# A change to a kernel

A Trainium2 kernel in Tile for eight cores. Each change is traced through the code before it is run; then its result is given, and at the end why.

## The inputs

From the reference program:

~~~python
D_MODEL = 2048
BATCH = 1
SEQ = 256
DEPTH = 2
N_MEM = 256
NUM_MIXERS = 2
N_A = (DEPTH + 1) // 2
N_B = DEPTH // 2
MIX_WIDTH = (3 * D_MODEL) // 4
XA_HEADS = 4
XA_WIDTH = D_MODEL - MIX_WIDTH
XA_DIM = XA_WIDTH // XA_HEADS
HGRN_HEAD_DIM = 128
HGRN_HEADS = MIX_WIDTH // HGRN_HEAD_DIM
GLA_HEADS = 4
GLA_KEY_WIDTH = MIX_WIDTH // 2
GLA_DK = GLA_KEY_WIDTH // GLA_HEADS
GLA_DV = MIX_WIDTH // GLA_HEADS
GLA_GATE_RANK = 16
GLA_GATE_NORMALIZER = 16.0
CHUNK = 64
D_FF = ((8 * D_MODEL // 3 + 255) // 256) * 256
EPS = 1e-6
HGRN_IN = 4 * MIX_WIDTH + XA_WIDTH
GLA_IN = 2 * GLA_KEY_WIDTH + 2 * MIX_WIDTH + GLA_GATE_RANK + XA_WIDTH
kernel_name = "hgrn2_gla_interleaved_memxattn_trunk"
_drawn_inputs = setup_float32
def setup_float32(seed: int = 0) -> dict:
    key = jax.random.key(0)
    ks = jax.random.split(key, 20)
    f32 = jnp.float32
    def nrm(k, shape, scale):
        return jax.random.normal(k, shape, f32) * scale
    def gain(k, shape):
        return 1.0 + 0.02 * jax.random.normal(k, shape, f32)
    return {
        "x": jax.random.normal(ks[0], (BATCH, SEQ, D_MODEL), f32),
        "mem": jax.random.normal(ks[1], (BATCH, N_MEM, D_MODEL), f32),
        "norm_mix": gain(ks[2], (DEPTH, D_MODEL)),
        "norm_ffn": gain(ks[3], (DEPTH, D_MODEL)),
        "norm_mem": gain(ks[4], (D_MODEL,)),
        "norm_final": gain(ks[5], (D_MODEL,)),
        "hgrn_w_in": nrm(ks[6], (N_A, D_MODEL, HGRN_IN), D_MODEL ** -0.5),
        "hgrn_lb_logits": nrm(ks[7], (N_A, MIX_WIDTH), 0.5),
        "hgrn_onorm": gain(ks[8], (N_A, HGRN_HEAD_DIM)),
        "gla_w_in": nrm(ks[9], (N_B, D_MODEL, GLA_IN), D_MODEL ** -0.5),
        "gla_w_gk": nrm(ks[10], (N_B, GLA_GATE_RANK, GLA_KEY_WIDTH), GLA_GATE_RANK ** -0.5),
        "gla_b_gk": nrm(ks[11], (N_B, GLA_KEY_WIDTH), 0.01),
        "gla_onorm": gain(ks[12], (N_B, GLA_DV)),
        "w_mem_kv": nrm(ks[13], (DEPTH, D_MODEL, 2 * XA_WIDTH), D_MODEL ** -0.5),
        "w_out": nrm(ks[14], (DEPTH, D_MODEL, D_MODEL), D_MODEL ** -0.5),
        "w_gate_up": nrm(ks[15], (DEPTH, D_MODEL, 2 * D_FF), D_MODEL ** -0.5),
        "w_down": nrm(ks[16], (DEPTH, D_FF, D_MODEL), D_FF ** -0.5),
    }
def setup_float32(seed=0):
    import zlib
    import numpy as np
    out = dict(_drawn_inputs(seed))
    spreads = {}
    factors = {'norm_ffn': 2.727,
     'norm_mem': 8.0,
     'norm_final': 7.528,
     'hgrn_onorm': 4.132,
     'gla_b_gk': 25.355,
     'gla_onorm': 40.937}
    for name, (base, spread) in spreads.items():
        noise = np.random.default_rng([zlib.crc32(name.encode()), seed]).standard_normal(out[name].shape)
        drawn = base * np.exp(spread * noise) if base else spread * noise
        out[name] = __import__('jax').numpy.asarray(drawn.astype(out[name].dtype))
    for name, factor in factors.items():
        out[name] = (out[name] * factor).astype(out[name].dtype)
    return out
def setup_inputs():
    return {k: jnp.asarray(v).astype(jnp.bfloat16) for k, v in setup_float32(0).items()}
~~~

## The kernel

This version passes the check below. Parts that the changes do not touch are left out, as marked.

~~~python
import concourse.bass as bass
from concourse import mybir
from concourse.masks import make_identity
BF = mybir.dt.bfloat16
F32 = mybir.dt.float32
ALU = mybir.AluOpType
AF = mybir.ActivationFunctionType
AX = mybir.AxisListType.X
D = 2048
T = 128
KT = 16
MIXW = 1536
FF = 704
EPS = 1e-6
ALL = [list(range(8))]
PIECE = 1024
HOP = 140
class Op:
    def __init__(self, eng, name, fn, args, kw):
        self.eng, self.fn, self.args, self.kw, self.ready = eng, fn, args, kw, None
        if "out" in kw:
            outs, rest = [kw["out"]], list(args)
# ... lines 23 to 47 left out
def span(a):
    name, sz = a.tensor.name, 4 if a.dtype == F32 else 2
    if not isinstance(a.offset, int):
        return name, 0, 1 << 30
    lo = a.offset % a.ap[0][0] if a.ap[0][0] else a.offset
    return name, lo * sz, (lo + sum(st * (n - 1) for st, n in a.ap[1:]) + 1) * sz
class Token:
    count = 0
    def __init__(self):
        Token.count += 1
        self.tensor, self.name = self, f"token{Token.count}"
class Eng:
    def __init__(self, obj, eng):
        self.obj, self.eng = obj, eng
    def __getattr__(self, name):
        fn = getattr(self.obj, name)
        return lambda *a, **k: Op(self.eng, name, fn, a, k)
class Alloc:
    def __init__(self, tag, shape, name, dt=F32, reserve=0):
        self.tag, self.shape, self.name, self.dt, self.reserve = tag, shape, name, dt, reserve
class Sched:
    def __init__(self, psum):
        self.psum, self.live, self.freed = psum, {t: 0 for t in psum}, {t: [0] for t in psum}
        self.tag, self.free_at, self.wr, self.rd, self.ev, self.th, self.n = {}, {}, {}, {}, {}, [], 0
        self.free_at["DMA"], self.now = 1000, 0
        self.depth = 1060 * 1024
        self.cols, self.sent, self.wait = {}, {}, {}
    def load(self, o, n, small):
        t0 = max(self.free_at["DMA"], self.now + 1300)
        t = t0 + n / 333 * (2 if small else 1)
        self.free_at["DMA"] = t
        nm, lo, hi = span(o)
        self.wr.setdefault(nm, []).append((lo, hi, t + 900, "DMA"))
    def fire(self, name):
        self.ev[name] = self.now
    def spawn(self, prio, gen):
        self.n += 1
        th = {"p": prio, "n": self.n, "g": gen, "t": self.now, "x": None}
        self.step(th, None, True)
    def release(self, ap):
        nm = ap.tensor.name
        tag = self.tag.pop(nm)
        self.live[tag] -= 1
        self.freed[tag].append(max([r[2] for r in self.rd.get(nm, [])] + [r[2] for r in self.wr.get(nm, [])] + [0]))
    def step(self, th, val, first=False):
        try:
            x = next(th["g"]) if first else th["g"].send(val)
        except StopIteration:
            if not first:
                self.th.remove(th)
            return
        th["x"] = x
        if first:
            self.th.append(th)
    def ready(self, op, t):
        for nm, lo, hi in op.src:
            for a, b, e, g in self.wr.get(nm, ()):
                if a < hi and lo < b:
                    t = max(t, e + (HOP if g != op.eng else 0))
        for nm, lo, hi in op.outs:
            for rec in (self.wr, self.rd):
                for a, b, e, g in rec.get(nm, ()):
                    if a < hi and lo < b and g != op.eng:
                        t = max(t, e + HOP)
        return t
# ... lines 113 to 147 left out
    def run(self):
        while self.th:
# ... lines 150 to 169 left out
            elif isinstance(x, Alloc):
                pool, k = self.psum[x.tag]
                ap = pool.tile(x.shape, x.dt, name=x.name, tag=x.tag) if pool else Token()
# ... lines 173 to 190 left out
def input_shard_spec():
    return {}
def kernel(tc, ins, outs):
# ... lines 194 to 204 left out
    with ExitStack() as es:
        cst = es.enter_context(tc.tile_pool(name="cst", bufs=1))
        wp = es.enter_context(tc.tile_pool(name="wp", bufs=1))
        rp = es.enter_context(tc.tile_pool(name="rp", bufs=1))
        ap_ = es.enter_context(tc.tile_pool(name="act", bufs=1))
        pmm = es.enter_context(tc.tile_pool(name="pmm", bufs=5, space=bass.MemoryType.PSUM))
        psm = es.enter_context(tc.tile_pool(name="psm", bufs=3, space=bass.MemoryType.PSUM))
        wdmas = []
        def wdma(o, i):
# ... lines 214 to 220 left out
            for d, z in reversed(wdmas):
                tot += z
                if tot > S.depth and d is not ins_:
                    tc.add_manual_dep(ins_.ins, d.ins.name,
# ... lines 225 to 228 left out
        def act_t(shape, dt, tag, bufs=1):
            return ap_.tile(shape, dt, name=tag, tag=tag, bufs=bufs)
        WAIT = {'Q00': 1123, 'X10': 2694, 'X00': 1026, 'P00': 1144, 'Q01': 769, 'P10': 2519, 'Q10': 431, 'P01': 1344, 'Q02': 687, 'X01': 1037, 'X11': 2231, 'Q11': 1670, 'KVB0': 2393, 'P02': 887, 'Q03': 700, 'P11': 1171, 'Q12': 1237, 'P03': 370, 'Q04': 370, 'X02': 868, 'X12': 540, 'Q13': 370}
        S = Sched({"mm": (pmm, 5), "sm": (psm, 3), "fx": (None, 2)})
        S.wait = WAIT
        mm = Eng(nc.tensor, "PE").matmul
        tr = Eng(nc.tensor, "PE").transpose
        V, A, G = Eng(nc.vector, "DVE"), Eng(nc.scalar, "ACT"), Eng(nc.gpsimd, "POOL")
        def after(ns, op):
            op.late = ns
            return op
        def bc(ap, axis, n):
            u = ap.unsqueeze(axis)
            s = list(u.shape)
            s[axis] = n
            return u.to_broadcast(s)
        xh = []
        for h in range(2):
            t = wp.tile([128, D], BF, name=f"x{h}", tag=f"gu{h}")
# ... lines 248 to 254 left out
        vec = cst.tile([33, 128], BF, name="vec")
# ... lines 256 to 260 left out
        vec2 = cst.tile([12, 128], BF, name="vec2")
        nc.gpsimd.memset(vec2[:], 0.0)
        xo = cst.tile([128, 2, 256], BF, name="xo")
# ... lines 264 to 272 left out
        idf = cst.tile([128, 128], F32, name="idf")
        make_identity(nc, idf[:])
        idb = cst.tile([128, 128], BF, name="idb")
        nc.vector.tensor_copy(idb[:], idf[:])
        onf = cst.tile([128, 128], F32, name="onf")
        nc.gpsimd.memset(onf[:], 1.0)
        onb = cst.tile([128, 128], BF, name="onb")
        nc.gpsimd.memset(onb[:], 1.0)
        epst = cst.tile([128, 1], F32, name="epst")
        nc.gpsimd.memset(epst[:], EPS)
        one1 = cst.tile([128, 1], F32, name="one1")
        nc.gpsimd.memset(one1[:], 1.0)
        reg = cst.tile([128, 8], BF, name="reg")
        nc.gpsimd.memset(reg[:], 0.0)
        reg2 = cst.tile([128, 1], BF, name="reg2")
        nc.vector.tensor_copy(reg2[:], reg[:, bass.ds(par, 1)])
        regp = psm.tile([128, 512], F32, name="regp", tag="sm")
        nc.tensor.matmul(regp[0:8, 0:1], lhsT=reg[:], rhs=reg[:, bass.ds(part, 1)], start=True, stop=True)
        S.warm = lambda o, first: nc.tensor.matmul(o, lhsT=idb[:, 0:o.shape[0]], rhs=onb[:], start=first, stop=first,
                                                   skip_group_check=not first)
        msk = cst.tile([128, 128], F32, name="msk")
# ... lines 294 to 297 left out
        def W(o, i):
            op = Op("SP", "load", wdma, (o, i), {})
            op.src, op.outs, op.cost = [], [], 0
            op.ready = S.free_at["DMA"] - 3200
            return op
        def now(gen):
            try:
                while True:
                    op = next(gen)
                    op.fn(*op.args)
                    if len(wdmas) > 12 and small:
                        o_, i_ = small.pop()
                        nc.sync.dma_start(out=o_, in_=i_)
                        S.load(o_, 40000, False)
            except StopIteration as e:
                return e.value
        def load_win(key, tag, col, width, src, splits=2):
            parts = []
            n = KT // splits
            for s in range(splits):
                t = wp.tile([128, n, width], BF, name=f"{key}_{s}", tag=tag[s] if isinstance(tag, tuple) else f"{tag}_{s}")
# ... lines 319 to 328 left out
        def load_w0(nm, off):
            w0[nm] = now(load_win("w0" + nm, "win" + nm, bass.ds(c0 + off, 256), 256, hin))
# ... lines 331 to 333 left out
        memr = wp.tile([64, D], BF, name="memr", tag="gu2")
# ... lines 335 to 338 left out
        wk0 = wp.tile([128, KT, 256], BF, name="wk0", tag="dn1")
        memT = wp.tile([128, KT, 64], BF, name="memT", tag="dnx")
        memf = wp.tile([128, KT, 64], F32, name="memf", tag="gu7")
        mscr = wp.tile([64, D], BF, name="mscr", tag="gu3")
        memL = wp.tile([128, KT, 64], BF, name="memL", tag="gu4")
        def load_mat(o, src, col):
            for k0 in range(0, KT, 4):
                yield W(o[:, k0:k0 + 4], src[k0 * 128:(k0 + 4) * 128, col].rearrange("(k p) c -> p k c", p=128))
        wk, wv = [lambda k, lo: wk0[:, k, lo:lo + 128]], []
        def load_kv(l):
            kv = ins["w_mem_kv"][l]
            if l == 0:
                yield from load_mat(wk0, kv, bass.ds(pair * 256, 256))
            else:
                f = yield from load_win("wk1", ("gu0", "gu1"), bass.ds(pair * 256, 256), 256, kv)
                wk.append(lambda k, lo: f(k, lo, lo + 128))
            g = yield from load_win(f"wv{l}", ("gu5", "gu6") if l == 0 else ("gu2", "gu3"), bass.ds(pair * 256 + 512, 256), 256, kv)
            wv.append(lambda k, lo: g(k, lo, lo + 128))
# ... lines 357 to 359 left out
        vc = cst.tile([128, 33], F32, name="vc")
        vc2 = cst.tile([128, 12], F32, name="vc2")
        def vecs():
            ps = yield Alloc("sm", [128, 512], "pvec")
            pv_ = ps.bitcast(BF)[:, 0:33]
            yield tr(pv_, vec[:], idb[0:33, 0:33])
            yield V.tensor_copy(vc[:], pv_)
            S.release(ps)
            S.fire("vc")
# ... lines 369 to 382 left out
        def gain_T(src, col, hi, lo, done, pr):
            n = [0]
            def low(ps0, ps, g):
                tf = act_t([128, 8, T], F32, "asrc", 2)
                ks = slice(g * 8, g * 8 + 8)
                for k in range(8):
                    yield A.activation(tf[:, k], ps[:, k], AF.Copy, scale=vc[:, col + g * 8 + k:col + g * 8 + k + 1])
                S.release(ps0)
                yield G.tensor_tensor(lo[:, ks, :], tf[:], hi[:, ks, :], ALU.subtract)
                n[0] += 1
                if n[0] == 2:
                    S.fire(done + "lo")
            yield "vc"
            for g in range(2):
# ... lines 397 to 401 left out
                yield V.tensor_tensor(hi[:, ks, :], ps, bc(vc[:, col + g * 8:col + g * 8 + 8], 2, T), ALU.mult)
                S.spawn(pr, low(ps0, ps, g))
            S.fire(done)
        xT, rt0, rb0, hres = [None] * 2, [None] * 2, [None] * 2, [None] * 2
        rt0t = cst.tile([128, 2], F32, name="rt0t")
        xT2 = wp.tile([128, 2, KT, T], BF, name="xT2", tag="dn0")
        xL2 = wp.tile([128, 2, KT, T], BF, name="xL2", tag="wo")
        def xrs(h):
            ss = act_t([128, 1], F32, f"ssx{h}")
            yield A.activation(xL2[:, h].rearrange("p k t -> p (k t)"), xh[h][:], AF.Square, accum_out=ss[:])
            S.fire(f"xsq{h}")
            rt0[h], rb0[h] = yield from rs_from_tok(ss[:], f"rs{h}", rt=rt0t[:, h:h + 1])
            S.fire(f"rs0{h}")
        def xprep(h):
            xT[h] = xT2[:, h]
            yield f"xsq{h}"
            yield from gain_T(xh[h], 0, xT[h], xL2[:, h], f"xT{h}", 12)
        def late():
            yield "q01"
            ps = yield Alloc("sm", [128, 512], "pvec2")
            pv2 = ps.bitcast(BF)[:, 0:12]
            yield tr(pv2, vec2[:], idb[0:12, 0:12])
            yield V.tensor_copy(vc2[:], pv2)
            S.release(ps)
            for h in range(2):
                p0 = yield Alloc("sm", [128, 512], "pho")
                ps = p0.bitcast(BF)[:, 0:256].rearrange("p (a t) -> p a t", t=T)
                for a in range(2):
# ... lines 430 to 433 left out
            for a in range(2):
                yield V.tensor_scalar_mul(dgain[:, a], idf[:], vc2[:, 6 + a:7 + a])
            S.fire("late")
        P_, Q_, X_ = [], [], []
        for h in range(2):
            P_.append(rp.tile([128, 8, 2, T], BF, name=f"P{h}"))
            Q_.append(rp.tile([128, 8, 258], BF, name=f"Q{h}"))
            X_.append(rp.tile([128, 8, T], BF, name=f"X{h}"))
        KVB = rp.tile([128, 8, 2, 128], BF, name="KVB")
        cc = es.enter_context(tc.collective(replica_groups=ALL, sems=23, shared_outs=[t[:] for t in P_ + Q_ + X_ + [KVB]]))
        sems = list(cc.sems)
        def send(dst, src, repeat=None, rearrange=None):
            s = sems.pop(0)
            op = Op("POOL", "send", lambda d, x: cc.remote_dma_broadcast_einops(d, x, remote_sem=s, repeat=repeat,
                                                                                 rearrange=rearrange), (dst, src), {})
            n = 2 * 128 * 8 if repeat else 2 * 128
            for d in src.shape[1:]:
                n *= d
            op.outs, op.cost, op.send, op.dur = [], 60, span(dst), n / 360
            inc = yield op
            return s, inc, dst
        def recv(tk):
            op = Op("POOL", "recv", lambda d: cc.wait_inc(tk[0], tk[1], acquire=[d]), (tk[2],), {})
            op.src, op.cost = list(op.outs), 60
            yield op
# ... lines 459 to 466 left out
        def mem_rs():
            yield "xT1"
            ss = act_t([128, 1], F32, "ssm")
            yield A.activation(mscr[:], memr[:], AF.Square, accum_out=ss[0:64])
            mrs[:] = yield from rs_from_tok(ss[0:64], "rm", 1, n=64)
            S.fire("mrs")
        def mem_prep():
# ... lines 474 to 481 left out
            S.release(ps0)
            yield A.copy(memT[:], memf[:])
            S.fire("memT")
            yield V.tensor_tensor(memL[:], memf[:], memT[:], ALU.subtract)
            S.fire("memTlo")
        def mem_kv(l):
            mt = memT
            if l == 1:
                yield "xq0"
                yield "kvw0"
                mt = wp.tile([128, KT, 64], BF, name="memT1", tag="winx_0")
# ... lines 493 to 496 left out
            if l == 0:
                vp = yield Alloc("mm", [128, 2, 64], "vp0")
            def prod(ps, w, m, first, last):
                for u in range(2):
                    for k in range(KT):
                        yield after(2500 if l == 1 and first and u == k == 0 else 0, mm(ps[:, u], lhsT=w(k, u * 128), rhs=m[:, k, :], start=first and u == 0 and k == 0,
                                 stop=last and k == KT - 1, skip_group_check=True))
            yield from prod(kp, wk[l], mt, True, l == 1)
            if l == 0:
                yield from prod(vp, wv[l], memT, True, True)
                yield "memTlo"
                yield from prod(kp, wk[l], memL, False, True)
                S.fire("kvw0")
            yield "mrs"
# ... lines 511 to 524 left out
            else:
# ... lines 526 to 528 left out
                vp = yield Alloc("mm", [128, 2, 64], "vp1")
                yield from prod(vp, wv[l], mt, True, True)
                S.fire("kvw1")
                yield V.tensor_tensor(two(kvm[:, 1]), vp[:], rb2, ALU.mult)
# ... lines 533 to 536 left out
        def kv_in(l, tks):
# ... lines 538 to 547 left out
            else:
# ... lines 549 to 552 left out
                yield V.tensor_copy(quart(vf), src(128))
            p0 = yield Alloc("sm", [128, 512], "pvT")
            pv_ = p0.bitcast(BF)[:, 0:256].rearrange("p (m d) -> p m d", m=2)
            for m in range(2):
# ... lines 557 to 563 left out
        def xatt(l, qT, rt, K, vl, lo, dst):
            yield f"kv{l}"
            sc = yield Alloc("sm", [128, 256], "xsc")
            yield mm(sc[:], lhsT=qT[:], rhs=K[:], start=True, stop=True)
            s1 = act_t([128, 1], F32, "xsc1", 2)
            yield V.tensor_scalar_mul(s1[:], rt, 128.0 ** -0.5)
# ... lines 570 to 573 left out
            Pt = act_t([128, 256], BF, "xP", 1)
            sm = act_t([128, 1], F32, "xsm", 2)
            yield A.activation(Pt[:], sc[:], AF.Exp, bias=nb[:], scale=s1[:], accum_out=sm[:])
            S.release(sc)
            ri = act_t([128, 1], F32, "xri", 2)
            yield V.reciprocal(ri[:], sm[:])
            Pn = act_t([128, 256], BF, "xPn", 1)
            yield V.tensor_scalar_mul(Pn[:], Pt[:], ri[:])
            pp0 = yield Alloc("sm", [128, 512], "xpT")
            pp = pp0.bitcast(BF)[:, 0:256].rearrange("p (m t) -> p m t", t=T)
            for m in range(2):
                yield tr(pp[:, m, :], Pn[:, m * 128:(m + 1) * 128], idb[:])
            PT = act_t([128, 2, T], BF, "xPT", 1)
            yield V.tensor_copy(PT[:], pp)
            S.release(pp0)
            yield f"vt{l}"
            op = yield Alloc("sm", [128, T], "xo")
            for m in range(2):
                yield mm(op[:], lhsT=vl(m), rhs=PT[:, m, :], start=m == 0, stop=m == 1)
            yield A.copy(dst, op[lo:128, :])
            S.release(op)
        def refs(c, nsub):
            return c[:].rearrange("p e (i s) -> p e i s", s=T // nsub)[:, :, :, T // nsub // 2 - 1]
        def decay_k(c, kk, np_, ne, nsub, scl):
            r = refs(c, nsub)
            ks = act_t([np_, ne, nsub, T], BF, "gks")
            for e in range(ne):
                dk = act_t([np_, nsub, T], F32, "gdk")
                for i in range(nsub):
                    yield V.tensor_scalar(dk[:, i], c[:, e], r[:, e, i:i + 1], 60.0 / scl, ALU.subtract, ALU.min)
                yield A.activation(dk[:], dk[:], AF.Exp, scale=scl)
                yield V.tensor_tensor(ks[:, e], dk[:], bc(kk[:, e], 1, nsub), ALU.mult)
            return ks
        def decay_q(c, np_, ne, nsub, scl):
            L = T // nsub
            dq = act_t([np_, ne, T], F32, "gdq")
            yield V.tensor_tensor(dq[:].rearrange("p e (i s) -> p e i s", s=L),
                                  c[:].rearrange("p e (i s) -> p e i s", s=L), bc(refs(c, nsub), 3, L), ALU.subtract)
            yield A.activation(dq[:], dq[:], AF.Exp, scale=-scl)
            return dq
        def decay_state_k(c, kk, np_, ne, scl):
            ncl = act_t([np_, ne], F32, "gncl")
            yield V.tensor_scalar_mul(ncl[:], c[:, :, T - 1], -scl)
            ed = act_t([np_, ne, T], F32, "ged")
            for e in range(ne):
                yield A.activation(ed[:, e], c[:, e], AF.Exp, scale=scl, bias=ncl[:, e:e + 1])
            kd = act_t([np_, ne, T], BF, "gkd")
            yield V.tensor_tensor(kd[:], ed[:], kk[:], ALU.mult)
            return kd
        def decay_inter_q(c, qs, np_, ne, scl):
            ei = act_t([np_, ne, T], F32, "ged")
            yield A.activation(ei[:], c[:], AF.Exp, scale=-scl)
            qi = act_t([np_, ne, T], BF, "gqi")
            yield V.tensor_tensor(qi[:], qs[:], ei[:], ALU.mult)
            return qi
        def softplus_neg(xc, n):
            yield A.activation(xc, xc, AF.Exp, scale=-1.0)
            yield A.activation(xc, xc, AF.Ln, bias=one1[0:n, :])
        def silu_parts(x, xc):
            yield from softplus_neg(xc[:], 128)
            yield A.activation(xc[:], xc[:], AF.Exp, scale=-1.0)
        def clamp_x(ps, rb, n, tag):
            xs = act_t([128, n, T], F32, tag + "x", 2)
            yield V.tensor_tensor(xs[:], ps, bc(rb[:], 1, n), ALU.mult)
            xc = act_t([128, n, T], F32, tag + "c", BUFC.get(tag, 2))
            yield V.tensor_scalar_max(xc[:], xs[:], -40.0)
            return xs, xc
        BUFC = {}
# ... lines 642 to 673 left out
        def state0(kd, v):
            p0 = yield Alloc("sm", [128, 512], "pkd")
            pk = p0.bitcast(BF)[:, 0:256].rearrange("p (e t) -> p e t", t=T)
            for e in range(2):
# ... lines 678 to 680 left out
            S.release(p0)
            sp_ = yield Alloc("sm", [128, 2, T], "pS")
            for e in range(2):
                yield mm(sp_[:, e], lhsT=kdt[:, e], rhs=v[:, e * 128:(e + 1) * 128], start=True, stop=True)
            St = act_t([128, 2, T], BF, "S0")
            yield V.tensor_copy(St[:], sp_[:])
# ... lines 687 to 689 left out
        def gate0(h):
            yield f"g0{h}"
            if h == 1:
                yield "hgrn00"
            xg, sg = pr0[h]["g"]
            yield from silu_parts(xg, sg)
            gg = act_t([128, 2, T], F32, "gg")
            yield V.scalar_tensor_tensor(gg[:], xg[:], vc[:, 32:33], sg[:], ALU.mult, ALU.mult)
            pr0[h]["gg"] = gg
            S.fire(f"gg0{h}")
        def qsilu0(h):
            yield f"q0{h}"
            xq, sq_ = pr0[h]["q"]
            yield from silu_parts(xq, sq_)
            yield V.tensor_tensor(xq[:], xq[:], sq_[:], ALU.mult)
            pr0[h]["qs"] = xq
            S.fire(f"qs0{h}")
        def hgrn(h, ysend):
# ... lines 708 to 710 left out
            P = pr0[h]
# ... lines 712 to 729 left out
            if h == 1:
                yield "out00"
            sT = yield Alloc("sm", [128, 2, T], "sT")
            for e in range(2):
                for i in range(4):
                    yield mm(sT[:, e, i * 32:(i + 1) * 32], lhsT=ks[:, e, i, :], rhs=qp[:, e, i * 32:(i + 1) * 32],
                             start=True, stop=True)
            AT = act_t([128, 2, T], BF, "AT")
            yield V.tensor_tensor(AT[:], sT[:], bc(msk[:], 1, 2), ALU.mult)
# ... lines 739 to 743 left out
            else:
                S.spawn(4, state0(kd, v))
            o = yield Alloc("sm", [128, 2, T], "o")
            for e in range(2):
                yield mm(o[:, e], lhsT=v[:, e * 128:(e + 1) * 128], rhs=AT[:, e], start=True, stop=h == 0)
                if h == 1:
                    yield mm(o[:, e], lhsT=S0[0][:, e], rhs=qi[:, e], start=False, stop=True)
            sq = act_t([128, 2, T], BF, "sq", 2)
            yield A.activation(sq[:], o[:], AF.Square)
            osb = act_t([128, 2, T], F32, "osb", 2)
            yield V.tensor_copy(osb[:], o[:])
# ... lines 755 to 758 left out
            yield V.tensor_tensor(osb[:], osb[:], gg[:], ALU.mult)
            sb = yield Alloc("sm", [128, 2, T], "ssb")
            yield mm(sb[:], lhsT=onb[:], rhs=sq[:], start=True, stop=True)
            rr = act_t([128, 2, T], F32, "grr")
            yield A.activation(rr[:], sb[:], AF.Ln, bias=epst[:], scale=1.0 / 128)
# ... lines 764 to 771 left out
        def xatt0():
# ... lines 773 to 782 left out
            qT = act_t([128, T], F32, "xq0T")
            yield A.copy(qT[:], ps[:])
            S.release(ps)
            yield "rs00"
# ... lines 787 to 792 left out
        def in1(h):
# ... lines 794 to 796 left out
            P = pr1[h]
            def tile(ps, nm, lo, hi):
                for k in range(KT):
                    yield mm(ps, lhsT=w[nm](k, lo, hi), rhs=hT(k), start=k == 0, stop=k == KT - 1)
            def query():
                yield "w1x"
                X = yield Alloc("mm", [128, T], f"X1{h}", reserve=1)
                yield from tile(X[:], "x", 0, 128)
                S.fire(f"x1i{h}")
                S.spawn(3 + h, evac1(h, "x", X))
# ... lines 807 to 832 left out
        def evac1(h, nm, ps):
# ... lines 834 to 859 left out
            else:
                P["xqT"] = t = act_t([128, T], BF, "xqT", 2)
                yield A.copy(t[:], ps[:])
            if ps is not None:
                S.release(ps)
            S.fire(f"{nm}e1{h}")
        def gate1(h):
            yield f"ge1{h}"
            if h == 1:
                yield "gla10"
            P = pr1[h]
            xs, sg = P["gx"]
            yield from silu_parts(xs, sg)
            gg = act_t([128, 2, T], F32, "gg")
            for e in range(2):
                yield V.scalar_tensor_tensor(gg[:, e], xs[:, e], vc2[:, 10 + e:11 + e], sg[:, e], ALU.mult, ALU.mult)
            P["gg"] = gg
            S.fire(f"gg1{h}")
        def state1(kd, v):
            p0 = yield Alloc("sm", [128, 512], "pkd1")
            pk = p0.bitcast(BF)[:, 0:256].rearrange("p (e t) -> p e t", t=128)
            for e in range(2):
# ... lines 882 to 886 left out
            for e in range(2):
                sp_ = yield Alloc("sm", [128, 384], "pS1")
                yield mm(sp_[:], lhsT=kdt[:, e], rhs=v[:], start=True, stop=True)
                yield V.tensor_copy(St[:, e], sp_[:])
                S.release(sp_)
            S1[0] = St
            S.fire("S1")
        bg = cst.tile([128, 2], F32, name="bg")
        nc.gpsimd.memset(bg[:], 0.0)
        def bias1():
            yield "gue00"
            for p, e, q, n, j in ((0, 0, 0, 96, 8), (96, 0, 0, 32, 9), (0, 1, 32, 32, 9), (32, 1, 64, 32, 9)):
                yield V.tensor_copy(bg[p:p + n, e:e + 1], vc2[q:q + n, j:j + 1])
        def gla(h, ysend):
# ... lines 901 to 907 left out
            S.fire(f"glow{h}")
            gk = yield Alloc("sm", [128, 2, T], "gk")
            for j in range(2):
                yield mm(gk[:, j], lhsT=wgk[:, j * 128:(j + 1) * 128], rhs=gl[:], start=True, stop=True)
            sp = act_t([128, 2, T], F32, "fc", 2)
            for j in range(2):
# ... lines 914 to 929 left out
            else:
                qi = yield from decay_inter_q(c, qs, 128, 2, sc)
            sT = yield Alloc("sm", [128, T], "sT1")
            for i in range(2):
                for e in range(2):
                    yield mm(sT[:, i * 64:(i + 1) * 64], lhsT=ks[:, e, i, :], rhs=qp[:, e, i * 64:(i + 1) * 64],
                             start=e == 0, stop=e == 1)
            AT = act_t([128, 2, T], BF, "AT")[:, 0]
# ... lines 938 to 943 left out
            else:
                S.spawn(4, state1(kd, v))
            o = yield Alloc("sm", [128, 3, T], "o1")
            for j in range(3):
                yield mm(o[:, j], lhsT=v[:, j * 128:(j + 1) * 128], rhs=AT, start=True, stop=h == 0)
                if h == 1:
                    for e in range(2):
                        yield mm(o[:, j], lhsT=S1[0][:, e, j * 128:(j + 1) * 128], rhs=qi[:, e], start=False, stop=e == 1)
            sq = act_t([128, 3, T], BF, "sq", 2)
            yield A.activation(sq[:], o[:], AF.Square)
            osb = act_t([128, 2, T], F32, "osb", 2)
            yield V.tensor_copy(osb[:], o[:, 0:2])
# ... lines 956 to 958 left out
            yield V.tensor_tensor(osb[:], osb[:], P["gg"][:], ALU.mult)
            sb = yield Alloc("sm", [128, T], "ssb1")
            for j in range(3):
                yield mm(sb[:], lhsT=onb[:], rhs=sq[:, j], start=j == 0, stop=j == 2)
            rr = act_t([128, 2, T], F32, "grr")[:, 0]
            yield A.activation(rr, sb[:], AF.Ln, bias=epst[:], scale=1.0 / 384)
# ... lines 965 to 969 left out
        def xatt1(h):
            yield f"xe1{h}"
            if h == 1:
                yield "xatt10"
            yield from xatt(1, pr1[h]["xqT"], st[h]["rt"], KT1, lambda m: Vt1[:, m, :], 64, ys[h][64:128, 1, :])
            S.fire(f"xatt1{h}")
            yield f"gla1{h}"
            tky[h] = yield from send(P_[h][:], ys[h][:], repeat="R p a t -> S p R a t")
            S.fire(f"y1{h}")
        st = [{}, {}]
        def put_ss(msg, p):
            yield V.tensor_copy(msg[:, 256:257], p)
            yield V.tensor_tensor(msg[:, 257:258], p, msg[:, 256:257], ALU.subtract)
        def h_exchange(h, hn, gcol, key):
            sq = act_t([128, 2, T], BF, "hsq")
            yield A.activation(sq[:], hn[:], AF.Square)
            msg = act_t([128, 258], BF, f"msg{h}")
            yield V.tensor_tensor(msg[:, 0:256].rearrange("p (a t) -> p a t", t=T), hn[:],
                                  bc(vc2[:, gcol:gcol + 2], 2, T), ALU.mult)
            p = yield Alloc("sm", [128, 1], "pss")
            for a in range(2):
                yield mm(p[:], lhsT=sq[:, a], rhs=onb[:, 0:1], start=a == 0, stop=a == 1)
            yield from put_ss(msg, p[:])
            S.release(p)
            tk = yield from send(Q_[h][:], msg[:], repeat="R p f -> S p R f")
            S.fire(f"hs{key}{h}")
            yield from recv(tk)
            st[h]["hT"] = lambda k, h=h: Q_[h][:, k // 2, (k % 2) * T:(k % 2 + 1) * T]
            S.fire(f"hr{key}{h}")
            ss = act_t([128, 1], F32, f"ssr{h}", 2)
            yield after(2500 if h and key[0] == "f" else 0,
                        V.reduce_sum(ss[:], Q_[h][:, :, 256:258], axis=mybir.AxisListType.XY))
            st[h]["rt"], st[h]["rb"] = yield from rs_from_tok(ss[:], f"rs{h}", late=2500 if key[0] == "f" else 700)
            S.fire(f"rs{key}{h}")
        def load_out0():
            w = ins["w_out"][0]
            t = wp.tile([128, 16, 256], BF, name="wo0", tag="wo")
            for k0 in range(0, 16, 4):
                yield W(t[:, k0:k0 + 4], w[k0 * 128:(k0 + 4) * 128, own].rearrange("(k p) c -> p k c", p=128))
            return t
        def out0(h):
# ... lines 1011 to 1020 left out
            for a in range(2):
                cs = slice(a * 128, a * 128 + 128)
                for hd in range(4):
                    yield mm(ps[:, a], lhsT=wo0[:, 12 + hd, cs], rhs=X_[0][:, 2 * hd + h, :],
                             start=a == 0 and hd == 0, stop=False, skip_group_check=True)
            yield from recv(tky[h])
            for a in range(2):
                cs = slice(a * 128, a * 128 + 128)
                for hd in range(12):
                    j, m = hd // 3, hd % 3
                    R, e = (2 * j, m) if m < 2 else (2 * j + 1, 1)
                    op = after(3000 if h and a == hd == 0 else 0,
                               mm(ps[:, a], lhsT=wo0[:, hd, cs], rhs=P_[h][:, R, e, :], start=False, stop=hd == 11,
                                  skip_group_check=True))
                    op.spare = ps4[:, 3]
                    yield op
            hn = hres[h]
            yield V.tensor_tensor(hn[:], ps, hn[:], ALU.add)
            S.release(ps4)
            S.fire("out0" + str(h))
            yield from h_exchange(h, hn, 0, "f0")
        def load_out1():
            w = ins["w_out"][1]
            yr = w[0:1536, own].rearrange("(r q) c -> q r c", q=192)
            t = wp.tile([128, 2, 8, 256], BF, name="wo1", tag="wo")
            for r0 in (0, 4):
                rs_ = slice(r0, r0 + 4)
                yield W(t[:, 0, rs_], yr[0:128, rs_])
                yield W(t[0:64, 1, rs_], yr[128:192, rs_])
                yield W(t[64:128, 1, rs_], w[1536 + r0 * 64:1536 + (r0 + 4) * 64, own].rearrange("(r p) c -> p r c", p=64))
            return t
        def out1(h):
# ... lines 1053 to 1056 left out
            for a in range(2):
                cs = slice(a * 128, a * 128 + 128)
                for r in range(8):
                    for e in range(2):
                        yield after(3000 if h and a == r == e == 0 else 0,
                                    mm(ps[:, a], lhsT=wo1[:, e, r, cs], rhs=P_[h][:, r, e, :],
                                       start=r == 0 and e == 0, stop=r == 7 and e == 1))
            hn = hres[h]
            yield V.tensor_tensor(hn[:], ps[:], hn[:], ALU.add)
            S.release(ps)
            yield from h_exchange(h, hn, 4, "f1")
        def load_gu(l, free=()):
            w = ins["w_gate_up"][l]
            tl = []
            wgu[l] = lambda k, lo: tl[k // 2][:, k % 2, lo:lo + 128]
            for s in range(8):
# ... lines 1073 to 1075 left out
                t = wp.tile([128, 2, 2 * FF], BF, name=f"gu{l}_{s}", tag=f"gu{s}")
# ... lines 1077 to 1083 left out
        at2 = [cst.tile([128, 2, T], BF, name=f"at2_{h}") for h in range(2)]
# ... lines 1085 to 1087 left out
        def load_dnx0():
            nonlocal dnx
            dnx = wp.tile([128, D], BF, name="dnx", tag="dnx")
            nc.gpsimd.memset(dnx[64:128, :], 0.0)
            yield W(dnx[0:64, :], ins["w_down"][0][bass.ds(pid * FF + 640, 64), :])
        def load_dn(l):
            w = ins["w_down"][l]
            tl = []
            for s in range(4):
                if s % 2 == 0:
                    tt = wp.tile([128, 2, 5, 512], BF, name=f"dn{l}_{s}", tag=f"dn{s // 2}")
# ... lines 1099 to 1108 left out
        BANKS = [[0, 128, 768, 896], [256, 384, 1024, 1152], [512, 640, 1280]]
        def gu(l, h):
# ... lines 1111 to 1116 left out
            def one(b, k):
                for j, lo in enumerate(BANKS[b]):
                    yield mm(bk[b][:, j, :], lhsT=w(k, lo), rhs=hT(k),
                             start=k == 0 and j == 0, stop=k == KT - 1, skip_group_check=True)
            if by_k:
                for b in range(by_k):
# ... lines 1123 to 1126 left out
                        yield from one(b, k)
                for b in range(3):
                    if b >= by_k:
                        bk[b] = yield Alloc("mm", [128, 4, T], f"gu{h}{b}", reserve=1)
                    for k in range(12 if b < by_k else 0, KT):
                        yield f"wgu{l}{k // 2}"
                        yield from one(b, k)
                    S.spawn(6 + h, silu(l, h, b, bk[b]))
            else:
                for b in range(3):
                    bk[b] = yield Alloc("mm", [128, 4, T], f"gu{h}{b}", reserve=1)
                    for k in range(KT):
                        yield f"wgu{l}{k // 2}"
                        yield from one(b, k)
                    S.spawn(6 + h, silu(l, h, b, bk[b]))
            S.fire(f"gue{l}{h}")
        def silu(l, h, b, p):
            yield f"rsf{l}{h}"
            rb = st[h]["rb"]
            tok = yield Alloc("fx", None, "fx")
            at = act_t([128, 2, T], BF, f"at{b}", 2) if b < 2 else at2[h]
            xg = act_t([128, 2, T], F32, "fxg", 2)
            yield V.tensor_tensor(xg[:], p[:, 0:2], bc(rb[:], 1, 2), ALU.mult)
            xc = act_t([128, 2, T], F32, "fxc", 2)
            yield V.tensor_scalar_max(xc[:], xg[:], -40.0)
            yield from silu_parts(xg, xc)
            yield V.tensor_tensor(xg[:], xg[:], xc[:], ALU.mult)
            if b < 2:
                yield V.tensor_tensor(at[:], p[:, 2:4], xg[:], ALU.mult)
            else:
                yield V.tensor_tensor(at[:, 0], p[:, 2], xg[:, 0], ALU.mult)
                yield V.tensor_tensor(at[0:64, 1], p[64:128, 1], xg[0:64, 1], ALU.mult)
            S.release(p)
            S.release(tok)
            st[h]["at"][b] = at
            S.fire(f"at{b}{l}{h}")
        def dn(l, h):
            yield f"wdn{l}"
            yield f"at0{l}{h}"
            yield f"at1{l}{h}" if h == 0 else f"gue{l}{h}"
            w, at = wdn[l], st[h]["at"]
            src = act_t([128, 8, 2, T], BF, "asrc", 2)
            left = [4]
            ps = [None] * 4
            last = h == 1
            def part(s, k0, k1):
                for k in range(k0, k1):
                    for j in range(4):
                        col = s * 512 + j * 128
                        if last:
                            col = (s % 2) * 1024 + j * 256 + (s // 2) * 128
                        lh = w[col // 512][:, k, col % 512:col % 512 + 128] if k < 5 else dnx[:, col:col + 128]
                        yield mm(ps[s][:, j], lhsT=lh, rhs=at[k // 2][:, k % 2, :], start=k == 0 and j == 0, stop=k == 5,
                                 skip_group_check=True)
            def copy(s):
                if last:
                    dst = src[:].rearrange("p s a t -> p (s a) t")[:, s * 4:s * 4 + 4]
                else:
                    dst = src[:, 2 * s:2 * s + 2].rearrange("p s a t -> p (s a) t")
                yield (A.copy(dst, ps[s][:]) if s % 2 == 0 else V.tensor_copy(dst, ps[s][:]))
                S.release(ps[s])
                left[0] -= 1
                if last and left[0] == 2:
                    S.fire(f"dnc_a{l}")
                if left[0] == 0:
                    S.fire(f"dnc{l}{h}")
            early = 2 if h == 0 else 4
            for s in range(early):
                ps[s] = yield Alloc("mm", [128, 4, T], f"dn{h}{s}")
                yield from part(s, 0, 2 if h else 4)
            if last:
                S.spawn(2, reduce_last(l, src))
            if h:
                yield f"at1{l}{h}"
                for s in range(early):
                    yield from part(s, 2, 4)
            yield f"at2{l}{h}"
            for s in range(4):
                if s < early:
                    yield from part(s, 4, 6)
                else:
                    ps[s] = yield Alloc("mm", [128, 4, T], f"dn{h}{s}")
                    yield from part(s, 0, 6)
                S.spawn(2, copy(s))
            S.fire(f"dn{l}{h}")
            if not last:
                yield f"dnc{l}{h}"
                S.spawn(2 + h if l == 0 else 20, reduce(l, h, src))
        def reduce_last(l, src):
            yield f"dnc_a{l}"
            sv = src[:].rearrange("p s a t -> p (s a) t")
            tks, hn = [], hres[1]
            tks.append((yield from send(X_[0][:], sv[:, 0:8], rearrange="R p S t -> S p R t")))
            yield f"dnc{l}1"
            tks.append((yield from send(X_[1][:], sv[:, 8:16], rearrange="R p S t -> S p R t")))
            for a in range(2):
                yield from recv(tks[a])
                ps = yield Alloc("mm", [128, T], f"rd{a}")
                for r in range(8):
                    yield after(1000 if l == r == 0 else 0,
                                mm(ps[:], lhsT=idb[:], rhs=X_[a][:, r], start=r == 0, stop=r == 7))
                ht = act_t([128, 2, T], F32, "htmp")
                yield V.tensor_tensor(ht[:, 0], ps[:], st[1]["rb"][:], ALU.mult)
                S.release(ps)
                yield V.tensor_tensor(hn[:, a], ht[:, 0], hn[:, a], ALU.add)
            if l == 0:
                yield from h_exchange(1, hn, 2, "10")
            else:
                yield from final(1, hn)
        def reduce(l, h, src):
            tk = yield from send(P_[h][:], src[:], rearrange="R p S a t -> S p R a t")
            yield from recv(tk)
            ht = act_t([128, 2, T], F32, "htmp")
            yield V.reduce_sum(ht[:].rearrange("p a t -> p (a t)"), P_[h][:].rearrange("p r a t -> p (a t) r"), axis=AX)
            yield V.tensor_tensor(ht[:], ht[:], bc(st[h]["rb"][:], 1, 2), ALU.mult)
            hn = hres[h]
            yield V.tensor_tensor(hn[:], ht[:], hn[:], ALU.add)
            if l == 0:
                yield from h_exchange(h, hn, 2, "10")
            else:
                yield from final(h, hn)
        def final(h, hn):
            sq = act_t([128, 2, T], BF, "hsq")
            yield A.activation(sq[:], hn[:], AF.Square)
            pt = yield Alloc("sm", [128, 257], "pfin")
            for a in range(2):
                yield mm(pt[:, a * 128:(a + 1) * 128], lhsT=hn[:, a], rhs=dgain[:, a], start=True, stop=True)
            for a in range(2):
                yield mm(pt[:, 256:257], lhsT=sq[:, a], rhs=onb[:, 0:1], start=a == 0, stop=a == 1)
            msg = act_t([128, 258], BF, f"msg{h}")
            yield A.copy(msg[:, 0:256], pt[:, 0:256])
            yield from put_ss(msg, pt[:, 256:257])
            S.release(pt)
            tk = yield from send(Q_[h][:], msg[:], repeat="R p f -> S p R f")
            yield from recv(tk)
            ss = act_t([128, 1], F32, f"ssr{h}", 2)
            yield V.reduce_sum(ss[:], Q_[h][:, :, 256:258], axis=mybir.AxisListType.XY)
            lt_ = act_t([128, 1], F32, f"flt{h}")
            yield A.activation(lt_[:], ss[:], AF.Ln, bias=epst[:], scale=1.0 / D)
            rt = act_t([128, 1], F32, f"frt{h}")
            yield A.activation(rt[:], lt_[:], AF.Exp, scale=-0.5)
            fo = wp.tile([128, 8, 256], BF, name=f"fo{h}", tag=f"gu{h}")
            yield V.tensor_scalar_mul(fo[:, 0:4], Q_[h][:, 0:4, 0:256], rt[:])
            yield V.tensor_scalar_mul(fo[:, 4:8], Q_[h][:, 4:8, 0:256], rt[:])
            for c in range(2):
                nc.sync.dma_start(out=out[0, h * T:(h + 1) * T, c * 1024:c * 1024 + 1024],
                                  in_=fo[:, c * 4:c * 4 + 4].rearrange("p r c -> p (r c)"))
        ys = [act_t([128, 2, T], BF, f"ys{h}") for h in range(2)]
        xsd = act_t([128, T], BF, "xsd")
        gl = cst.tile([128, T], BF, name="gl")
        nc.gpsimd.memset(gl[:], 0.0)
        wgk = cst.tile([128, 256], BF, name="wgk")
        nc.gpsimd.memset(wgk[:], 0.0)
        dgain = cst.tile([128, 2, 128], F32, name="dgain")
        tkx, tky = [None, None], [None, None]
        wgu, wdn = {}, {}
        w1 = {}
        wo0 = wo1 = None
        def loader():
            nonlocal wo0, wo1
            yield "xT1lo"
            yield from load_gu(0, ((2, "memr"), (3, "wo0"), (4, "kvw0")))
            yield "in01"
            yield "memT1"
            yield from load_dnx0()
            yield from load_dn(0)
            gin = ins["gla_w_in"][0]
            wdma(wgk[64:80, 0:192], ins["gla_w_gk"][0, :, bass.ds(head * 192, 192)])
            w1["g"] = yield from load_win("w1g", "wing", bass.ds(pid * 192 + 3072, 256), 256, gin)
            for j_, p_ in enumerate(w1["g"].parts):
                yield W(p_[:, :, 192:208], gin[j_ * 1024:(j_ + 1) * 1024, 4608:4624].rearrange("(k p) c -> p k c", p=128))
            S.fire("w1g")
            w1["kq"] = []
            for j_, tag in enumerate(("winf_0", "winf_1", "winq_0", "winq_1")):
                t = wp.tile([128, 4, 512], BF, name=f"w1kq_{j_}", tag=tag)
# ... lines 1302 to 1320 left out
        def load_wo0():
            nonlocal wo0
            yield "xq0"
            wo0 = yield from load_out0()
            S.fire("wo0")
# ... lines 1326 to 1351 left out
        E = mybir.EngineType
# ... lines 1353 to 1355 left out
~~~

## The check

Each version is built for the chip and then run in the instruction-level simulator with its race detector on. The run must end, and the outputs must be finite and agree with the reference within bounds. A version can fail by a data race, a semaphore race, a deadlock, NaN or inf, wrong values, a read of memory that it has not written, or a refusal by the build. The simulator fills memory that was never written with NaN and refuses most reads of bytes that still belong to an earlier tile. Tile gives a tile its slot at its first write; tiles of one tag take their slots in the order in which the code first writes them, while other ready work may be reordered; a deadlock over slots is found when the kernel is built. The race detector takes semaphore waits and drains, with what follows from them, as order. Queue order serves between TensorE's matmuls and transposes, except in the row-tile case below; on another engine it does not order a compute instruction's write after an earlier compute instruction's read, whatever the distance. It also counts as data races, when nothing orders them, two engines on one PSUM bank and 32-partition quadrant, reads included; two matmuls from different row tiles of one tiling mode into one bank and quadrant; and two Pool instructions in which different Q7 cores both read or both write the same 16 partitions, the cores being counted from each operand's start partition. A wait on an engine's compute instruction covers its earlier compute instructions. Most reads of SBUF or PSUM bytes last written under another tensor's name are refused, padding included.

## Change 1, to the kernel above

~~~diff
--- before.py
+++ after.py
@@ -1166,7 +1166,7 @@
             yield f"at1{l}{h}" if h == 0 else f"gue{l}{h}"
             w, at = wdn[l], st[h]["at"]
             src = act_t([128, 8, 2, T], BF, "asrc", 2)
-            left = [4]
+            left, low = [4], [2]
             ps = [None] * 4
             last = h == 1
             def part(s, k0, k1):
@@ -1186,7 +1186,8 @@
                 yield (A.copy(dst, ps[s][:]) if s % 2 == 0 else V.tensor_copy(dst, ps[s][:]))
                 S.release(ps[s])
                 left[0] -= 1
-                if last and left[0] == 2:
+                low[0] -= s < 2
+                if last and s < 2 and low[0] == 0:
                     S.fire(f"dnc_a{l}")
                 if left[0] == 0:
                     S.fire(f"dnc{l}{h}")
@@ -1247,16 +1248,17 @@
                 yield from final(h, hn)
         def final(h, hn):
             sq = act_t([128, 2, T], BF, "hsq")
-            yield A.activation(sq[:], hn[:], AF.Square)
-            pt = yield Alloc("sm", [128, 257], "pfin")
+            msg = act_t([128, 258], BF, f"msg{h}")
+            p = yield Alloc("sm", [128, 1], "pfs")
             for a in range(2):
-                yield mm(pt[:, a * 128:(a + 1) * 128], lhsT=hn[:, a], rhs=dgain[:, a], start=True, stop=True)
-            for a in range(2):
-                yield mm(pt[:, 256:257], lhsT=sq[:, a], rhs=onb[:, 0:1], start=a == 0, stop=a == 1)
-            msg = act_t([128, 258], BF, f"msg{h}")
-            yield A.copy(msg[:, 0:256], pt[:, 0:256])
-            yield from put_ss(msg, pt[:, 256:257])
-            S.release(pt)
+                yield A.activation(sq[:, a], hn[:, a], AF.Square)
+                pt = yield Alloc("sm", [128, 128], "pfin")
+                yield mm(pt[:], lhsT=hn[:, a], rhs=dgain[:, a], start=True, stop=True)
+                yield mm(p[:], lhsT=sq[:, a], rhs=onb[:, 0:1], start=a == 0, stop=a == 1)
+                yield (A.copy if a else V.tensor_copy)(msg[:, a * 128:(a + 1) * 128], pt[:])
+                S.release(pt)
+            yield from put_ss(msg, p[:])
+            S.release(p)
             tk = yield from send(Q_[h][:], msg[:], repeat="R p f -> S p R f")
             yield from recv(tk)
             ss = act_t([128, 1], F32, f"ssr{h}", 2)
~~~

### Trace

1. The hunks, in order.
- `left, low = [4], [2]`: a second counter list, local to one `dn(l, h)` call.
- In `copy(s)`: `low[0] -= s < 2`, and `dnc_a{l}` fires on `last and s < 2 and low[0] == 0` instead of `left[0] == 2`. It touches the event that lets `reduce_last` send `sv[:, 0:8]`.
- In `final`: `msg` is created earlier (tag `msg{h}`). A new PSUM tile `p` `[128, 1]`, tag `sm`, takes the sum of squares. The body loops over `a`, squaring one half, taking a `[128, 128]` `pt` (tag `sm`), doing two matmuls, copying on DVE for a=0 and ACT for a=1, then releasing. `put_ss` reads `p`, which is then released. Send and recv are untouched.

2. The counter. `low[0] -= s < 2` parses as subtracting the comparison, 1 for s=0,1 and 0 for s=2,3. It assigns an item of a closed-over list, so no unbound local appears. The `low` function inside `gain_T` is in another scope. In order 0,1,2,3: low goes 2→1→0→0→0, and the event fires at s=1. In order 0,2,1,3: 1, 1, 0, 0, firing at s=1 as the third copy. In order 2,3,0,1 it fires at the last copy, just before `dnc{l}1` in the same call. The `s < 2` term stops a second firing when s=2 or 3 finds low at 0.

3. Is the half sent the half copied? For `last`, `dst` is `[:, s*4:s*4+4]` of the flattened `src`, so s=0 fills 0..3 and s=1 fills 4..7. `send(X_[0][:], sv[:, 0:8], ...)` reads exactly those. The new condition names these two writers, whereas the old one counted any two. The second send waits `dnc{l}1`, fired at `left[0] == 0`, when 8..15 are written as well. Can `reduce_last` wait for ever? All four copies are spawned unconditionally by `S.spawn(2, copy(s))` for s=0..3, and none waits on `reduce_last`, so low reaches 0. For h=0, `last` is False and the counter is inert.

4. Remote buffers. Could the `X_[0]` send now overtake a peer's read of the earlier contents? The trigger is never earlier than the second copy, so against the old condition it moves only later. The number of sends is the same: two in `reduce_last` and one in `final`, so the 23 semaphores still suffice. `final` still sends `Q_[h]` after data derived from `recv` in `reduce` or `reduce_last`, because `msg` comes from `hn`. A peer's contribution to that receive follows its `dn(1, h)`, whose activations follow its `gu(1, h)`, the last reader of the earlier `Q_[h]` as weights' moving operand. That order is unaltered.

5. Shapes in `final`. `hn[:, a]` and `dgain[:, a]` are F32 `[128, 128]`, giving `pt[t, d]`, copied to `msg` columns `a*128` to `a*128+128`: 0..127, then 128..255. `sq[:, a]` as `lhsT` against `onb[:, 0:1]` gives `[128, 1]` in `p`. Columns 256 and 257 are written by `put_ss`. All 258 columns have a writer before the send. DVE and ACT reading PSUM and writing BF in SBUF is legal. In `put_ss` the `tensor_tensor` has one PSUM input, `p`, and one SBUF input, `msg[:, 256:257]`, which meets the one-PSUM-tensor limit the Trainium skill gives for VectorE.

6. Accumulation. The `p` group opens with `start` at a=0 and closes at a=1, with `mm(pt[:], ..., start=True)` for a=1 between. Does that second `start` clear the first group's bits? The Trainium skill's PSUM page states the clear covers the whole 2 KiB bank of its output in the written quadrants, and only that bank. `p` and `pt` are separate tiles and PSUM tiles are padded to a bank, so both live at once means two banks. Nothing else writes `p`, and the sum is intact. Putting `p` inside `pt` would have been lost when `pt` is released, and this version avoids that.

7. Slots of `sm`, three of them. One `final` holds `p` and one `pt`: two. If `final(0)` and `final(1)` overlap, two `p` tiles plus one `pt` make three. The thread holding the `pt` needs no further slot until `S.release(pt)`, so it proceeds, releases, and the other gets its turn. Does another thread hold `sm` while waiting then? `reduce_last`, `dn` and `gu` allocate from `mm`; the attention and recurrence users are finished before layer 1's `dn` output exists. `p` is first written after the first `pt`, by `mm(p[:])`. In code order at most three tiles lie between Alloc and release, so a fourth first write always has an earlier tile whose accesses are all already issued. The build finds no slot cycle here. The admission lines in `run` are left out; this rests on the slot count given to `Sched`.

8. Tag `hsq`, one buffer, is the sharper question: `sq` is now written twice, with the a=1 write after the a=0 copy. If `final(1)` issued its first `sq` write between the two writes of `final(0)`, its ACT write would precede, in code order, an ACT write that the older tile needs for its release. Does that close a cycle? The newer tile lacks a slot and waits; only if ACT's order is not pinned, as by `tc.manual_schedule`, may the a=1 activation of the older tile be placed ahead, and its matmul then frees the slot. Dependent work of `final(1)` follows its own square.

9. Would that interleaving arise at all? `final(0)` hangs off `reduce(1, 0)`, started after `dn(1, 0)`, while `final(1)` needs all of `dn(1, 1)`, two exchanges and sixteen reduction matmuls. `final(0)` has priority 20, so it may slip, but the window is one matmul pair and one copy. The choosing lines of `run` are left out, so a small chance remains.

10. Race checks. At a=1, `pt` may take the bank of the a=0 `pt`, read by DVE; Tile orders the new matmul after that read through the release. `p` is written by PE at a=0 and a=1 and read by DVE only after; ACT never touches it. The a=1 square writes `sq[:, 1]` while PE may read `sq[:, 0]`: disjoint bytes. `msg` halves are written by two engines in disjoint columns, and the send reads the tile with all writers tracked. `msg{h}` still takes its slot at its first write, the a=0 copy, after the earlier message's send has read it. Creating the handle earlier changes nothing.

11. Weighing. The counter hunk tightens the condition to the two real writers. The riskiest new access is the long-lived `p` held across two `pt` allocations; `S.release(pt)` inside the loop closes it, leaving three live tiles at most. The remaining doubt is the split `hsq` write under an overlap of the two `final` threads. The forecast is a pass.

Verdict before the run: it passes the check (chance of passing: 85 in 100).

### Result

The version passed the check.

## Why change 1 passed

A near version read memory that it had not written, or went out of bounds:

~~~text
concourse.bass_interp.WorkerFailure: Worker process crashed during simulation: 1 (exit code 1), 3 (exit code 1), 6 (exit code 1), 7 (exit code 1), 8 (exit code 1)
Worker 1 raised RuntimeError: Attempt to read data for sbuf tensor asrc_3256 (id: 320) accessed memory that's potentially conflicting with
- asrc_1780 (line 230, id: 193)
~~~

From that version to this one:

~~~diff
--- before.py
+++ after.py
@@ -1167,5 +1167,5 @@
             w, at = wdn[l], st[h]["at"]
             src = act_t([128, 8, 2, T], BF, "asrc", 2)
-            left = [4]
+            left, low = [4], [2]
             ps = [None] * 4
             last = h == 1
@@ -1187,5 +1187,6 @@
                 S.release(ps[s])
                 left[0] -= 1
-                if last and left[0] == 2:
+                low[0] -= s < 2
+                if last and s < 2 and low[0] == 0:
                     S.fire(f"dnc_a{l}")
                 if left[0] == 0:
~~~

The place most exposed is the first send in `reduce_last`, which waits for `dnc_a{l}` and then reads `sv[:, 0:8]`. For the last half, `copy(s)` fills `[:, s * 4:s * 4 + 4]`, so those eight groups come from s=0 and s=1 alone.

The near version fires on `left[0] == 2`, that is, after any two of four copies. Even s go to ACT and odd s to DVE, each a thread of its own, so s=2 can finish before s=1. The send is then written into the program before a writer of its source. Tile orders a read only after writes that precede it in the code, so the read meets bytes of the older tile in that slot. The message agrees, without naming the reader: a read of `asrc_3256` conflicts with `asrc_1780`, two tiles of tag `asrc`. Whether s=0 or s=1 was the late one is not printed.

Here `low[0] -= s < 2` counts only the two writers of that half, and `if last and s < 2 and low[0] == 0:` fires once, after both. The rule comes from the code and the message.

The kernel before the change has the same `left[0] == 2`; its copies presumably were issued with s=0 and s=1 first, an order that the reworked `final` could shift. That order is not printed.

On a chip. No chip run of this version is shown, and a pass in the simulator leaves that open.

The trace in hindsight. Steps 2 and 3 decided it: the counter now names the two copies that fill `sv[:, 0:8]`.

Step 8's reordering does not hold here: the older tile's a=1 square is not a first write, but `tc.manual_schedule` pins ACT to the written order, so it could not go ahead of a newer tile that waits for the slot, and that interleaving would deadlock the build.

Step 7's "at most three tiles" counts only `final`. `h_exchange` and others also take `sm`, and it ends on the left-out lines of `run`. Step 9 rests there too, as stated. Step 4's peer order was argued partly through left-out lines of `gu`.

The pass settles the doubts about `hsq` and `sm` for this build's schedule only.

To carry over. When an event releases a read of part of a tile, check that its counter counts exactly the writers of that part, not any equal number of writers whose threads may finish in another order.
